# A change to a kernel

A Trainium2 kernel in raw Bass. Each change is traced through the code before it is run; then its result is given, and at the end why.

## The inputs

From the reference program:

~~~python
D_MODEL = 1024
BATCH = 1
SEQ = 512
DEPTH = 1
HEAD_DIM = 64
ROPE_DIM = HEAD_DIM // 4
ROPE_THETA = 500000.0
DIFF_HEADS = 4
DIFF_V_DIM = 2 * HEAD_DIM
NSA_HEADS = 8
NSA_KV_HEADS = 2
NSA_GROUP = NSA_HEADS // NSA_KV_HEADS
N_BRANCH = 3
CMP_BLOCK = 32
CMP_STRIDE = 16
CMP_HIDDEN = 4 * HEAD_DIM
SEL_BLOCK = 64
SEL_TOP_N = 16
WINDOW = 512
D_FF = 2816
Q_BLOCK = 128
SEL_Q_CHUNK = 64
MIX_WIDTH = DIFF_HEADS * DIFF_V_DIM + NSA_HEADS * HEAD_DIM
IN_SIZES = (DIFF_HEADS * 2 * HEAD_DIM, DIFF_HEADS * 2 * HEAD_DIM, DIFF_HEADS * DIFF_V_DIM,
            NSA_HEADS * HEAD_DIM) + (NSA_KV_HEADS * HEAD_DIM,) * 6 + (NSA_HEADS * N_BRANCH,)
IN_WIDTH = sum(IN_SIZES)
EPS = 1e-6
NEG_INF = -1e30
FORCE_SCORE = 1e9
DEPTH_2 = 2
N_MEM = 256
MIX_WIDTH_2 = D_MODEL
MEM_HEADS = 4
MEM_WIDTH = MEM_HEADS * HEAD_DIM
MAIN_WIDTH = MIX_WIDTH_2 - MEM_WIDTH
SB_HEADS = MAIN_WIDTH // HEAD_DIM
CONV_WIDTH = 3
D_FF_2 = -(-8 * D_MODEL // (3 * 256)) * 256
N_A_LAYERS = DEPTH_2 // 2
def setup_inputs(seed=0):
    out = dict(first_inputs(seed))
    for name, value in second_inputs(seed + 1).items():
        if name != "x":
            out[name + "_2"] = value
    return out
def setup_inputs(seed=0):
    import zlib
    import numpy as np
    out = dict(_drawn_inputs(seed))
    spreads = {}
    factors = {'lambda_k1': 8.0,
     'lambda_q2': 8.0,
     'cmp_pe_k': 8.0,
     'mix_norm_2': 3.147,
     'kv_norm_2': 37.273,
     'ffn_norm_2': 4.401,
     'mem_norm_2': 8.0,
     'final_norm_2': 8.23}
    for name, (base, spread) in spreads.items():
        noise = np.random.default_rng([zlib.crc32(name.encode()), seed]).standard_normal(out[name].shape)
        drawn = base * np.exp(spread * noise) if base else spread * noise
        out[name] = jnp.asarray(drawn.astype(out[name].dtype))
    for name, factor in factors.items():
        out[name] = (out[name] * factor).astype(out[name].dtype)
    return out
~~~

## The kernel

This version passes the check below. Parts that the changes do not touch are left out, as marked.

~~~python
from contextlib import ExitStack
import numpy as np
import concourse.bass as bass
from concourse import mybir
P = 128
S = 512
NT = S // P
D = 1024
KC = D // P
FF = 2816
FC = FF // P
M = 256
DH = 64
# ... lines 14 to 16 left out
NCMP = 31
# ... lines 18 to 20 left out
RING = 4
LOADS = RING // 2
PARTS = [("gu0", 2 * FC), ("down0", FC), ("mem0", 4),
         ("proj1", 31), ("out1", 8), ("gu1", 2 * FC), ("down1", FC), ("mem1", 4),
         ("projA", 20), ("outA", 8), ("gu2", 2 * FC), ("down2", FC),
         ("projB", 8), ("kv", 12), ("outB", 8), ("gu3", 2 * FC), ("down3", FC)]
# ... lines 27 to 33 left out
GAINS = ["mem", "ff1_pre", "ff1_post", "mix_pre", "mix_post", "ff2_pre", "ff2_post",
         "mixA", "ffnA", "kv", "mixB", "ffnB", "final"]
GCOL = {g: KC * i for i, g in enumerate(GAINS)}
# ... lines 37 to 42 left out
K_ONE, K_NEG, K_TRI, K_ID, K_COS, K_SIN, K_ROW = 0, 128, 256, 384, 512, 1024, 1536
NCONST = K_ROW + 32
B_ID, B_CAUSAL, B_STRICT, B_CMP = 0, 128, 256, 384
NCONSTB = B_CMP + NT * 32
# ... lines 47 to 53 stand in the diff
    NIDX[_name], SQ0[_name], ADD0[_name] = _i, _q, _a
    _q += _n
    _a += max(_n - 1, 0) - LAST_ALONE.get(_name, 0)
PROJ = {
# ... lines 58 to 68 left out
MEM_SLOTS = {"mixA": tuple(range(5, 16)), "mixB": (4, 5, 6, 7, 9, 10, 11, 12, 13, 14, 15)}
# ... lines 70 to 84 left out
OUT_ORDER = {"out1": tuple(range(KC)), "outA": (0, 1, 2, 3, 4, 6, 7, 5), "outB": (6, 7, 0, 1, 2, 3, 4, 5)}
# ... lines 86 to 115 left out
XU = {n: i for i, n in enumerate(["mixA", "ffnA", "mixB", "ffnB"])}
# ... lines 117 to 152 left out
def number_quads():
    plans, s, q, e, o = {}, 0, 0, 0, 0
    for part in ("mix1", "mixA", "mixB"):
        plans[part] = attention_quads(part)
        for x in plans[part]:
            x["q"], x["e"], x["o"] = q, e, o
            for m, y in enumerate(x["members"]):
# ... lines 160 to 171 left out
TILE_END = {t: n for n, t in enumerate(t for t, x in enumerate(ATT["mix1"]) if x["end"] and t >= 4)}
LAG_C = 2
MIX_AHEAD = 7
SCORES_AT = {-3: ((0, 1), (2,)), -2: ((3,), (4,)), -1: ((5,), (6,))}
EXPS_AT = {-3: (0, 1, 2), -2: (3, 4), -1: (5, 6)}
# ... lines 177 to 186 stand in the diff
POOL_X_AT = 3
X_ON_DVE = {"down0": tuple(range(KC)), "out1": (0, 1), "down1": tuple(range(KC))}
Y_ORDER = {"down0": (5, 6, 7, 0, 1, 2, 3, 4), "down1": (5, 6, 7, 0, 1, 2, 3, 4)}
XBANK = (0, 1, 2, 3, 4, 7, 5, 6)
LASTX = (0, 0, KC - 1, KC - 1)
SIDE = {"ff1": 2, "proj1": 2, "ff2": 3, "projA": 2, "ffnA": 2, "projB": 2, "kv": 2, "ffnB": 2}
SSQ_AT = {"ff1": 4, "proj1": 3, "ff2": 4, "projA": 3, "ffnA": 3, "projB": 3, "ffnB": 3}
# ... lines 194 to 197 left out
def program(nc, xT, memT, wstream, small, consts, constsb, out):
    F, R, BF = mybir.dt.float32, mybir.dt.float32r, mybir.dt.bfloat16
    ALU, ACT, AX = mybir.AluOpType, mybir.ActivationFunctionType, mybir.AxisListType
    ctx = ExitStack()
    with ctx:
        def sb(name, shape, dt=F):
            return ctx.enter_context(nc.sbuf_tensor(name, shape, dt))
        def sem(name):
            return ctx.enter_context(nc.semaphore(name))
        X = sb("X", [P, KC, S])
        XH = sb("XH", [P, KC, S], R)
        XL = sb("XL", [P, KC, S], R)
        W = sb("WORK", [P, FC, S])
        RAW = sb("RAW", [P, RING, D])
        WH = sb("WH", [P, RING, KC, P], R)
        WL = sb("WL", [P, RING, KC, P], R)
        HH = sb("HH", [P, 2, S], R)
        HL = sb("HL", [P, 2, S], R)
        RSTD = sb("RSTD", [P, S])
        LNV = sb("LNV", [P, S])
        SQ = sb("SQ", [P, 2, S])
        TMP = sb("TMP", [P, 2, S])
        Y0 = sb("Y0", [P, S])
        SUMS = sb("SUMS", [P, 2, P], R)
        ACC = sb("ACC", [P, S])
        PB = sb("PB", [P, 4, S])
        PT = sb("PT", [P, 2, S])
        CST = sb("CST", [P, NCONST])
        CSB = sb("CSB", [P, NCONSTB], BF)
# ... lines 227 to 234 left out
        HID = sb("HID", [P, 2, 2, 2 * NCMP])
        KCT = sb("KCT", [P, 32])
        VC = sb("VC", [32, P])
        EPSB = sb("EPSB", [P, 1])
        RSTDM = sb("RSTDM", [P, M])
        LT = sb("LT", [P, 2, S])
        PS = ctx.enter_context(nc.psum_tensor("PS", [P, 8, S], F))
        Q = W
# ... lines 243 to 248 left out
        ESLOT = [PT[:, 0, :], PT[:, 1, :], TMP[:, 0, :], TMP[:, 1, :]]
        PSLOT = [PB[:, m, :] for m in range(4)] + [W[:, 20, :], W[:, 21, :], Y0[:, :], ACC[:, :]]
        Z = W[:, 16:20, :].rearrange("p a b -> p (a b)").rearrange("p (t c) -> p t c", t=2)[:, :, 0:S + 2]
        BH = HH[:, :, :].rearrange("p a b -> p (a b)")[:, 0:16 * 2 * NCMP].rearrange("p (l n) -> p l n", l=16)
        BL = HL[:, :, :].rearrange("p a b -> p (a b)")[:, 0:16 * 2 * NCMP].rearrange("p (l n) -> p l n", l=16)
        BT = PT[:, :, :].rearrange("p a b -> p (a b)")[:, 0:16 * 2 * NCMP]
        ONES, NEGS, TRI = CST[:, K_ONE:K_ONE + P], CST[:, K_NEG:K_NEG + P], CST[:, K_TRI:K_TRI + P]
        IDF = CST[:, K_ID:K_ID + P]
# ... lines 257 to 260 left out
        MEM_V = [W[:, 5, j * M:(j + 1) * M] for j in range(2)]
        YC = {k: W[:, 7 + k, :] for k in (5, 6, 7)}
        CSB_IN = W[:, 8:10, :].rearrange("p a b -> p (a b)")[:, 0:NCONSTB]
# ... lines 264 to 270 stand in the diff
                return XH[:, c, r], XL[:, c, r]
            return XH[:, k, 0:cols], XL[:, k, 0:cols]
        def gain(name, k):
            return SM[:, GCOL[name] + k:GCOL[name] + k + 1]
# ... lines 275 to 290 left out
        sq_ready = sem("sq_ready")
        sq_added = sem("sq_added")
        ssq_done = sem("ssq_done")
        ln_done = sem("ln_done")
        rstd_ready = sem("rstd_ready")
# ... lines 296 to 298 left out
        x_ready = sem("x_ready")
# ... lines 300 to 304 left out
        hk_ready = sem("hk_ready")
        last_hi, last_ready = sem("last_hi"), sem("last_ready")
        y_done = sem("y_done")
# ... lines 308 to 334 left out
        sb_qk, sb_clip, sb_exp, sb_ln = sem("sb_qk"), sem("sb_clip"), sem("sb_exp"), sem("sb_ln")
        sb_l, sb_hi, sb_lo = sem("sb_l"), sem("sb_hi"), sem("sb_lo")
        sb_tri, sb_a, sb_pv, sb_o = sem("sb_tri"), sem("sb_a"), sem("sb_pv"), sem("sb_o")
# ... lines 338 to 343 stand in the diff
        SBSTEPS = [(2 * c + r, j) for c in range(6) for j in range(NT - 1, -1, -1) for r in range(2)]
        def y_wait(eng, part, k):
            if part.startswith("out"):
                eng.wait_ge(unit_done, U0[part] + k + 1)
                return
            n = Y_ORDER[part].index(k) if part in Y_ORDER else k
            if n < KC - 1:
                eng.wait_ge(y_done, (KC - 1) * int(part[-1]) + n + 1)
            else:
                eng.wait_ge(unit_done, U0[part] + FC)
# ... lines 354 to 367 left out
        def _(sp):
            def load_x(k):
                sp.dma_start(X[:, k, :], xT[:, k * S:(k + 1) * S]).then_inc(x_in[k], 16)
            def load_half(u, h, done):
                cols = slice(h * D // 2, (h + 1) * D // 2)
                sp.dma_start(RAW[:, u, cols], wstream[0][:, u * D:(u + 1) * D][:, cols]).then_inc(done, 16)
            sp.dma_start(SM[:, 0:2 * KC], small[:, 0:2 * KC]).then_inc(gains_in, 16)
# ... lines 375 to 384 left out
            sp.dma_start(SM[:, 2 * KC:NSMALL], small[:, 2 * KC:NSMALL]).then_inc(small_in, 16)
            for s in range(1, LOADS):
                sp.dma_start(RAW[:, 2 * s:2 * s + 2, :].rearrange("p a b -> p (a b)"),
                             wstream[s]).then_inc(loaded[s], 16)
            sp.dma_start(CST[:, :], consts).then_inc(consts_in, 16)
            sp.dma_start(CSB_IN, constsb).then_inc(consts_in, 16)
            with sp.Fori(1, NLOAD // RING) as i:
                for s in range(LOADS):
                    sp.wait_ge(split_ready, i * RING + (2 * s + 2 - RING))
# ... lines 394 to 403 stand in the diff
                s = v % RING
                pool.wait_ge(hi_done, v + 1 if i is None else i * RING + (v + 1))
                pool.tensor_tensor(WL[:, s, :, :].rearrange("p a b -> p (a b)"), RAW[:, s, :],
                                   WH[:, s, :, :].rearrange("p a b -> p (a b)").bitcast(F),
# ... lines 408 to 420 left out
            def update_x(part):
                for k in range(KC):
# ... lines 423 to 425 left out
                    pool.tensor_tensor(X[:, k, :], X[:, k, :], TMP[:, k % 2, :],
                                       ALU.add).then_inc(xp_ready, 1)
            def low_softplus(a, b):
                for t, (h, j) in list(enumerate(SBSTEPS))[a:b]:
                    w = S - j * P
                    pool.wait_ge(sb_hi, t + 1)
                    pool.tensor_tensor(XL[:, t % 8, sb_cols(t, w)], LSLOT[t % 4][:, 0:w],
                                       XH[:, t % 8, sb_cols(t, w)].bitcast(F),
                                       ALU.subtract).then_inc(sb_lo, 1)
            for u, h in ((0, 0), (1, 0), (0, 1), (1, 1)):
                part = slice(h * KC // 2, (h + 1) * KC // 2)
                pool.wait_ge(hi_done if h else half_hi, u + 1)
                ins = pool.tensor_tensor(WL[:, u, part, :].rearrange("p a b -> p (a b)"),
                                         RAW[:, u, h * D // 2:(h + 1) * D // 2],
                                         WH[:, u, part, :].rearrange("p a b -> p (a b)").bitcast(F), ALU.subtract)
                ins.then_inc(split_ready if h else half_lo, 1)
            split_units(2, U0["gu1"] + POOL_X_AT)
            update_x("out1")
            split_units(U0["gu1"] + POOL_X_AT, U0["outB"] + 2)
            low_softplus(0, 8)
# ... lines 446 to 459 stand in the diff
                if v >= NLOAD:
                    return
                n = 16 * (v // RING + 1)
                act.wait_ge(loaded[(v // 2) % LOADS], n if i is None else i * 16 + n)
                act.activation(WH[:, v % RING, :, :].rearrange("p a b -> p (a b)"), RAW[:, v % RING, :],
                               ACT.Copy).then_inc(hi_done, 1)
# ... lines 466 to 469 left out
            def round_x(src, gain_name, ready, chunks=range(KC)):
                for k in chunks:
                    ready(k)
                    act.activation(split_x(gain_name, k)[0], src(k), ACT.Copy, scale=gain(gain_name, k)
                                   ).then_inc(xh_ready, 1)
            def squares(name, src, n, ready=None, after=None):
                for k in range(n):
                    if ready:
                        ready(k)
                    if k >= 2:
                        act.wait_ge(sq_added, ADD0[name] + max(k - 2, 1))
                    act.activation(SQ[:, k % 2, :], src(k), ACT.Square).then_inc(sq_ready, 1)
                    if after:
                        after(k)
            def rstd(name, n, bank, dst=None, cols=S):
                act.wait_ge(ssq_done, NIDX[name] + 1)
                ln = LNV[:, :] if dst is None else dst
                act.activation(ln, PS[:, bank, 0:cols], ACT.Ln, bias=EPSB[:, 0:1],
                               scale=1.0 / (n * P)).then_inc(ln_done, 1)
                act.wait_ge(ln_done, NIDX[name] + 1)
                act.activation(RSTD[:, :] if dst is None else dst, ln, ACT.Exp,
                               scale=-0.5).then_inc(rstd_ready, 1)
            def rstd_mem():
                rstd("mem", KC, 6, RSTDM[:, :], M)
            def mem_split(l, n):
                if n == 0:
                    act.wait_ge(hk_ready, (FC - 1) * l + 8)
# ... lines 497 to 502 left out
                elif n == 6 and l == 0:
                    act.activation(MEM_SQ, MEM_IN, ACT.Square).then_inc(mem_sq, 1)
            def pre_norm(name, ready, before_last=None, chunks=range(KC), after=None, late=None):
                def x(k):
                    return X[:, k, :]
# ... lines 508 to 511 left out
                round_x(x, name, wait, chunks)
# ... lines 513 to 516 left out
            def pre_norm_mem(name, part, mem):
                n = KC * POSTS_MEM.index(mem)
                def copy_back(k):
                    act.wait_ge(xn_ready, KC * XN["proj1" if mem == "mem0" else "projA"] + k + 1)
                    act.activation(X[:, k, :], PS[:, XBANK[k], :], ACT.Copy).then_inc(xc_done, 1)
                def y_returns(k):
                    if k > 5:
                        act.wait_ge(taken, JOBS[mem][2 * (k - 6) + 1]["t"] + 1)
                    act.activation(PS[:, XBANK[k], :], YC[k], ACT.Copy).then_inc(y_back, 1)
# ... lines 526 to 548 left out
            def post_norm(name, part):
                def ready(k):
# ... lines 551 to 572 left out
            def x_updated(stage):
                return lambda k: act.wait_ge(x_ready, KC * XU[stage] + k + 1)
            def x_normed(part):
                return lambda k: x_wait(act, part, k)
            def xh_left(part, stage):
                def ready(k):
# ... lines 579 to 585 left out
            def gate_up(l):
                u0 = U0[f"gu{l}"]
# ... lines 588 to 610 left out
            def down(l):
                u0 = U0[f"down{l}"]
# ... lines 613 to 778 left out
            def next_input(part, closed):
                if part == "projA":
                    chunks = OUT_ORDER["outA"][6:7] if closed else OUT_ORDER["outA"][0:6]
                elif part == "projB":
                    chunks = (KC - 1,) if closed else range(KC - 1)
# ... lines 784 to 800 left out
            def round_half(u, h, done):
                part = slice(h * KC // 2, (h + 1) * KC // 2)
                act.wait_ge(done, 16)
                act.activation(WH[:, u, part, :].rearrange("p a b -> p (a b)"),
                               RAW[:, u, h * D // 2:(h + 1) * D // 2], ACT.Copy).then_inc(hi_done if h else half_hi, 1)
# ... lines 806 to 815 left out
            act.activation(LAM[:, 2:4], PS[:, 6, 0:2], ACT.Exp).then_inc(lam_exp, 1)
            act.activation(SUMS[:, :, :].rearrange("p a b -> p (a b)"), CST[:, K_NEG:K_NEG + 2 * P],
                           ACT.Copy).then_inc(sums_ready, 1)
# ... lines 819 to 841 left out
            pre_norm("mixB", x_updated("ffnA"), lambda: refill("down2", 2, FC - 2))
# ... lines 843 to 845 left out
            def sb_weights(t):
# ... lines 847 to 850 left out
                act.activation(ASLOT[t % 4][:, 0:w], PS[:, t % SBANKS, 0:w], ACT.Exp).then_inc(sb_a, 1)
# ... lines 852 to 859 left out
                    act.wait_ge(o_taken, 10 + k - 5))
            refill("outB", KC - 1)
            pre_norm("ffnB", xh_left("outB", "mixB"))
# ... lines 863 to 899 stand in the diff
                have(u, i)
                for k in range(KC):
                    if k == 5 and middle:
# ... lines 903 to 905 left out
                    mm = three(PS[:, bank, 0:cols], WH[:, u % RING, k, :], WL[:, u % RING, k, :],
                               *split_x(stage, k, cols), k == 0, k == KC - 1)
                    if release and k < KC - 1:
                        mm.then_inc(xh_used, 1)
                mm.then_inc(unit_done, 1)
            def highs_first(units, stage):
                for u, _ in units:
                    have(u)
                for k in range(KC):
                    xh, xl = split_x(stage, k)
                    pe.wait_ge(xh_ready, KC * XN[stage] + k + 1)
                    for u, bank in units:
                        if k == 0 and bank:
                            pe.wait_ge(y_kept, bank)
                        pe.matmul(PS[:, bank, :], WH[:, u % RING, k, :], xh, start=k == 0, stop=False)
                        pe.matmul(PS[:, bank, :], WL[:, u % RING, k, :], xh, start=False, stop=False)
                    pe.wait_ge(xn_ready, KC * XN[stage] + k + 1)
                    for u, bank in units:
                        mm = pe.matmul(PS[:, bank, :], WH[:, u % RING, k, :], xl, start=False, stop=k == KC - 1)
                        if k == KC - 1:
                            mm.then_inc(unit_done, 1)
            def side_by_side(units, stage, alone=0, join=0, copied=None):
# ... lines 928 to 932 left out
                for n, (k, (u, bank)) in enumerate(steps):
# ... lines 934 to 948 left out
                    mm = three(PS[:, bank, :], WH[:, u % RING, k, :], WL[:, u % RING, k, :],
                               *split_x(stage, k), k == 0, k == KC - 1)
                    if k == KC - 1:
                        mm.then_inc(unit_done, 1)
            def mem_units(part, norm):
                copied = 3 * POSTS_MEM.index(part)
                if part == "mem0":
                    pe.wait_ge(y_copied, 2)
                    pe.wait_ge(mem_sum, 1)
                    pe.matmul(PS[:, 6, 0:M], ONES, MEM_ACC, start=True, stop=True).then_inc(ssq_done, 1)
                for j, x in enumerate(JOBS[part]):
# ... lines 960 to 967 left out
                    for k in range(KC):
                        mm = three(PS[:, 5 + j // 2, (j % 2) * M:(j % 2 + 1) * M], WH[:, u % RING, k, :],
# ... lines 970 to 973 left out
                    mm.then_inc(unit_done, 1)
            def ssq(name, bank):
                if name.startswith("sub"):
                    pe.wait_ge(sq_ready, SQ0[name] + 1)
                    src = SQ[:, 0, :]
                else:
                    pe.wait_ge(sq_added, ADD0[name] + KC - 1 - LAST_ALONE.get(name, 0))
                    src = ACC[:, :]
                if name in LAST_ALONE:
                    pe.matmul(PS[:, bank, :], ONES, src, start=True, stop=False)
                    for k in range(KC - LAST_ALONE[name], KC):
                        pe.wait_ge(sq_ready, SQ0[name] + k + 1)
                        mm = pe.matmul(PS[:, bank, :], ONES, SQ[:, k % 2, :], start=False, stop=k == KC - 1)
                    mm.then_inc(ssq_done, 1)
                    return
                pe.matmul(PS[:, bank, :], ONES, src, start=True, stop=True).then_inc(ssq_done, 1)
            def gate_up(l, stage):
                u0 = U0[f"gu{l}"]
# ... lines 992 to 1001 left out
                if l == 0:
                    pe.wait_ge(lam_prod, 1)
                    pe.matmul(PS[:, 6, 0:2], ONES, LAM[:, 0:2], start=True, stop=True).then_inc(lam_sum, 1)
# ... lines 1005 to 1012 left out
                for j in range(2):
                    features(u0 + 2 * (FC - 1) + j, 2 * ((FC - 1) % 2) + j, stage)
            def down(l):
                u0 = U0[f"down{l}"]
                def step(k, order=range(KC), i=None):
                    u = u0 + k
                    have(u, i)
                    n = (FC - 1) * l + k + 1
                    pe.wait_ge(hk_ready, n if i is None else i * RING + n)
                    for c in order:
                        if k == 0 and c == 0:
                            pe.wait_ge(gu_free, FC * (l + 1))
                        mm = three(PS[:, c, :], WH[:, u % RING, c, :], WL[:, u % RING, c, :],
                                   HH[:, k % 2, :], HL[:, k % 2, :], k == 0, False)
                    mm.then_inc(unit_done, 1)
                step(0, (4, 5, 6, 7, 0, 1, 2, 3))
                step(1)
                with pe.Fori(0, (FC - 2) // RING - 1) as i:
                    for s in range(RING):
                        step(2 + s, i=i)
                for k in range(FC - RING, FC - 2):
# ... lines 1034 to 1039 stand in the diff
                        if not 0 <= n < KC:
                            continue
                        bank = order[n]
                        if k == FC - 1:
                            if n == 0:
                                pe.wait_ge(last_ready, l + 1)
                            hi, lo = XH[:, LASTX[l], :], XL[:, LASTX[l], :]
                        else:
                            if n == 0:
                                pe.wait_ge(hk_ready, (FC - 1) * (l + 1))
                            hi, lo = HH[:, k % 2, :], HL[:, k % 2, :]
                        mm = three(PS[:, bank, :], WH[:, (u0 + k) % RING, bank, :],
                                   WL[:, (u0 + k) % RING, bank, :], hi, lo, False, k == FC - 1)
                        if n == KC - 1:
# ... lines 1054 to 1059 stand in the diff
                if x["kind"] == "sv" and x["j"] < 2:
                    pe.wait_ge(pt_ready, ATT["mixB"][-1]["e"] + ATT["mixB"][-1]["blocks"])
                if x["clear"]:
                    pe.wait_ge(turned, x["clear"])
                turned_in = MEM_V[x["j"] % 2] if x["kind"] == "mv" else SQ[:, f % 2, :]
                for t in range(2 if x["kind"] == "mv" else NT):
                    mm = pe.transpose(PS[:, flip_bank(x), t * P:(t + 1) * P], turned_in[:, t * P:(t + 1) * P], IDF)
                mm.then_inc(flipped, 1)
            def compress(x):
                kv, t, u = int(x["kind"] == "w1v"), x["j"], x["u"]
                have(u)
                if t == 0:
# ... lines 1072 to 1074 left out
                    else:
                        pe.wait_ge(rstd_ready, NIDX["mix_pre"] + 1)
                for n in range(4):
                    l = 4 * t + n
                    o = PS[0:2 * NCMP, 6, 0:256]
                    wh, wl = (w[:, u % RING, 2 * n:2 * n + 2, :].rearrange("p a b -> p (a b)")
# ... lines 1081 to 1083 left out
                    mm = pe.matmul(o, BH[:, l, :], wl, start=False, stop=l == 15)
                mm.then_inc(unit_done, 1)
            def compressed():
# ... lines 1087 to 1093 left out
                for g in range(NG):
                    n = slice(g * NCMP, (g + 1) * NCMP)
                    for hc in range(2):
                        mm = pe.matmul(PS[0:NCMP, 7, g * DH:(g + 1) * DH], HID[:, 1, hc, n], w2[:, 1, hc, :],
                                       start=hc == 0, stop=hc == 1)
                mm.then_inc(cmp_done, 1)
            def hidden_turned(kv):
                pe.wait_ge(hid_raw, kv + 1)
                for hc in range(2):
                    mm = pe.transpose(PS[:, 7, hc * DH:hc * DH + 2 * NCMP],
                                      Y0[0:2 * NCMP, hc * P:(hc + 1) * P], IDF[0:2 * NCMP, 0:2 * NCMP])
                mm.then_inc(hid_turned, 1)
# ... lines 1106 to 1114 left out
            def sb_strict(t):
                pe.matmul(PS[:, t % SBANKS, 0:P], IDB, CSB[:, B_STRICT:B_STRICT + P], start=False, stop=False,
                          skip_group_check=True).then_inc(sb_qk, 1)
            def sb_tail(t):
# ... lines 1119 to 1122 left out
                for n in range(NT - j):
                    col, width, m = n * P, w - n * P, SUMS[:, 1 if n == 0 else 0, :]
                    for part in (XH, XL):
                        mm = pe.matmul(bank[:, col:w], m, part[:, (t - 2 * n) % 8, sb_cols(t - 2 * n, width)], start=False,
# ... lines 1127 to 1210 left out
            def two_scores(part, ys):
# ... lines 1212 to 1216 left out
                for y in ys:
# ... lines 1218 to 1227 left out
                    mm = pe.matmul(PS[:, score_bank(y), 0:n], Q[r, c, i * P:(i + 1) * P], k, start=True,
# ... lines 1229 to 1233 left out
                for y in ys:
                    i = y["tile"]
                    if kind == "cmp":
                        mm = pe.matmul(PS[:, y["s"] % 4, 0:n], IDB, CSB[:, B_CMP + 32 * i:B_CMP + 32 * i + n],
                                       start=False, stop=True)
                    else:
                        mm = pe.matmul(PS[:, y["s"] % 4, n - P:n], IDB, CSB[:, B_CAUSAL:B_CAUSAL + P],
# ... lines 1241 to 1253 left out
            def transposes(x, b):
# ... lines 1255 to 1259 left out
                for y in x["members"]:
# ... lines 1261 to 1267 left out
                    mm = pe.transpose(PS[0:kp, 4 + e % 2, n * P:(n + 1) * P], src[:, b * P:b * P + kp], IDF)
                mm.then_inc(tr_done, 1)
            def values(part, x, b):
# ... lines 1271 to 1287 left out
                for g in range(2):
# ... lines 1289 to 1298 left out
                    mm = pe.matmul(o, v, PT[0:kp, e % 2, g * w:(g + 1) * w], start=start, stop=stop,
                                   skip_group_check=True)
# ... lines 1301 to 1326 left out
            def output(part, stage):
                order = OUT_ORDER[part]
                for units in ((0, 1), (2,), (3,), (4,), (5,), (6,), (7,)):
                    for j in units:
                        have(U0[part] + j)
                    for n, k in enumerate(order):
# ... lines 1333 to 1335 left out
                        for j in units:
                            u = U0[part] + j
                            mm = three(PS[:, j, :], WH[:, u % RING, k, :], WL[:, u % RING, k, :],
                                       XH[:, k, :], XL[:, k, :], n == 0, n == KC - 1)
                            if n == KC - 1:
                                mm.then_inc(unit_done, 1)
                            elif part != "out1" and j == KC - 1:
                                mm.then_inc(xh_used, 1)
# ... lines 1344 to 1354 left out
            pe.wait_ge(ln_done, NIDX["mix_post"] + 1)
# ... lines 1356 to 1380 left out
                    pe.wait_ge(sb_a, t - LAG_V + 2)
                    sb_values(t - LAG_V)
                    sb_values(t + 1 - LAG_V)
# ... lines 1384 to 1399 stand in the diff
            def chain(ins):
                chained[0] += 1
                ins.then_inc(dve_chain, 1)
                dve.wait_ge(dve_chain, chained[0])
            def low(stage, name, k, src):
                dve.wait_ge(xh_ready, KC * XN[stage] + k + 1)
                hi, lo = split_x(stage, k)
                dve.scalar_tensor_tensor(lo, src, gain(name, k), hi.bitcast(F),
                                         ALU.mult, ALU.subtract).then_inc(xn_ready, 1)
            def add_squares(name, chunks=range(1, KC)):
                for k in chunks:
                    if k >= KC - LAST_ALONE.get(name, 0):
                        continue
                    dve.wait_ge(sq_ready, SQ0[name] + k + 1)
                    if k >= 2:
                        dve.wait_ge(sq_added, ADD0[name] + k - 1)
                    dve.tensor_tensor(ACC[:, :], SQ[:, 0, :] if k == 1 else ACC[:, :],
                                      SQ[:, k % 2, :], ALU.add).then_inc(sq_added, 1)
            def low_o(stage, chunks):
                for k in chunks:
# ... lines 1420 to 1422 left out
            def gate_up(l):
                u0 = U0[f"gu{l}"]
                dve.wait_ge(rstd_ready, NIDX[PRE[l]] + 1)
                def step(f, i=None):
# ... lines 1427 to 1432 left out
                    dve.tensor_tensor(TMP[:, s, :], RSTD[:, :], PS[:, bank, :], ALU.mult).then_inc(g_scaled, 1)
                    dve.wait_ge(unit_done, u + 1)
                    dve.tensor_tensor(Y0[:, :], RSTD[:, :], PS[:, bank + 1, :], ALU.mult).then_inc(gu_free, 1)
                    dve.wait_ge(gu_free, n)
                    dve.wait_ge(silu_done, n)
                    dve.tensor_tensor(h, SQ[:, s, :], Y0[:, :], ALU.mult).then_inc(h_ready, 1)
# ... lines 1439 to 1445 left out
                for k in range(2):
                    dve.wait_ge(hk_hi, (FC - 1) * l + k + 1)
                    dve.tensor_tensor(HL[:, k, :], W[:, k, :], HH[:, k, :].bitcast(F),
                                      ALU.subtract).then_inc(hk_ready, 1)
                step(FC - 2)
                step(FC - 1)
            def down(l):
                dve.wait_ge(last_hi, l + 1)
                dve.tensor_tensor(XL[:, LASTX[l], :], W[:, FC - 1, :], XH[:, LASTX[l], :].bitcast(F),
                                  ALU.subtract).then_inc(last_ready, 1)
                turns = FC // 2 - (5 if l < 2 else 2)
                with dve.Fori(0, turns) as i:
                    for s in range(2):
                        dve.wait_ge(hk_hi, i * 2 + ((FC - 1) * l + s + 3))
                        dve.tensor_tensor(HL[:, s, :],
                                          W[:, bass.ds(i * 2 + (s + 2), 1), :].rearrange("p a b -> p (a b)"),
                                          HH[:, s, :].bitcast(F), ALU.subtract).then_inc(hk_ready, 1)
# ... lines 1463 to 1723 left out
            def scale(y):
# ... lines 1725 to 1774 left out
            def low_tile(n):
                i = TILE_ORDER[n]
                dve.wait_ge(xh_ready, KC * XN["out1"] + 4 + n + 1)
                dve.tensor_tensor(XL[:, 4:8, i * P:(i + 1) * P], W[:, 4:8, i * P:(i + 1) * P],
                                  XH[:, 4:8, i * P:(i + 1) * P].bitcast(F), ALU.subtract).then_inc(xn_ready, 1)
            def finish_heads(t):
# ... lines 1781 to 1784 left out
                if 0 <= h < 4:
                    dve.wait_ge(rstd_ready, NIDX[f"sub{h}"] + 1)
                    chain(dve.scalar_tensor_tensor(W[:, h, :], W[:, h, :], SM[:, C_SUB:C_SUB + 1], RSTD[:, :],
                                                   ALU.mult, ALU.mult))
                    dve.tensor_scalar(W[:, h, :], W[:, h, :], 1.0 - LAMBDA_INIT, None,
                                      ALU.mult).then_inc(sub_ready, 1)
# ... lines 1791 to 1793 left out
            dve.memset(EPSB[:, :], EPS).then_inc(eps_set, 1)
# ... lines 1795 to 1797 left out
            dve.tensor_tensor(LAM[:, 0:2], SM[:, C_LAM:C_LAM + 2], SM[:, C_LAM + 2:C_LAM + 4],
                              ALU.mult).then_inc(lam_prod, 1)
# ... lines 1800 to 1819 left out
            post("mix_post", "out1", "ff2", "ff2_pre")
# ... lines 1821 to 1835 left out
            low_o("outB", OUT_ORDER["outB"][0:4])
            sb_take(5)
            low_o("outB", OUT_ORDER["outB"][4:8])
# ... lines 1839 to 1860 stand in the diff
MEM_BY = {"proj1": "mem0", "projA": "mem1"}
def column_units(w):
    n = w.shape[1] // P
# ... lines 1864 to 1958 left out
~~~

## The check

Each version is built for the chip and then run in the instruction-level simulator with its race detector on. The run must end, and the outputs must be finite and agree with the reference within bounds. A version can fail by a data race, a semaphore race, a deadlock, NaN or inf, wrong values, a read of memory that it has not written, or a refusal by the build. The simulator fills memory that was never written with NaN and refuses most reads of bytes that still belong to an earlier tile.

## Change 1, to the kernel above

~~~diff
--- before.py
+++ after.py
@@ -47,7 +47,7 @@
 NORMS = [("ff1_pre", KC), ("mem", 0), ("ff1_post", KC), ("mix_pre", KC),
          ("sub0", 1), ("sub1", 1), ("sub2", 1), ("sub3", 1), ("mix_post", KC), ("ff2_pre", KC),
          ("ff2_post", KC), ("mixA", KC), ("ffnA", KC), ("mixB", KC), ("ffnB", KC), ("final", KC)]
-LAST_ALONE = {"mix_post": 1, "final": 3}
+LAST_ALONE = {"mix_post": 1}
 NIDX, SQ0, ADD0 = {}, {}, {}
 _q = _a = 0
 for _i, (_name, _n) in enumerate(NORMS):
@@ -177,10 +177,11 @@
 ON_POOL = (0, 1, 2)
 TOKENS = (slice(0, S // 2), slice(S // 2, S))
 ALL = slice(0, S)
-DVE_LAST = tuple((k, cols) for cols in TOKENS for k in (3, 4, 5, 6)) + ((7, ALL),)
-STORES_LAST = ((3, 1, TOKENS[0], 1), (4, 2, TOKENS[0], 3), (6, 1, TOKENS[0], 4),
-               (3, 2, TOKENS[1], 6), (5, 2, TOKENS[1], 8), (7, 1, ALL, 9))
-POOL_LAST = ((0, TOKENS[0]), (1, TOKENS[0]), (0, TOKENS[1]), (1, TOKENS[1]), (2, ALL))
+ON_DVE = (3, 4, 5, 6, 7)
+STORES_0 = ((3, 2, 2), (5, 3, 5))
+STORES_1 = ((3, 2, 7), (5, 2, 9), (7, 1, 10))
+SUMMED = (KC, KC - 2)
+ROOT_AT, SUM_AT, SCALE_AT = 4, 3, 5
 WARM = 12
 WARM_FIRST = 15
 HID_TURN = [("kw", 0), ("nq", 2)]
@@ -264,7 +265,7 @@
         IDB = CSB[:, B_ID:B_ID + P]
         ZEROS = LT[:, 0, :].bitcast(BF)
         YK = (None, PT[:, 0, :], PT[:, 1, :])
-        LAST_SQ = (TMP[:, 0, :], TMP[:, 1, :], Y0[:, :])
+        LAST_SQ = (SQ[:, 0, :], SQ[:, 1, :], TMP[:, 0, :], TMP[:, 1, :])
         def split_x(stage, k, cols=S):
             if stage.startswith("mem"):
                 c, r = 4 + k // 2, slice((k % 2) * M, (k % 2 + 1) * M)
@@ -338,6 +339,9 @@
         sums_ready = sem("sums_ready")
         out_ready, stored = sem("out_ready"), sem("stored")
         out_gained, out_root, out_pool = sem("out_gained"), sem("out_root"), sem("out_pool")
+        end_sq, end_added = sem("end_sq"), sem("end_added")
+        def end_part(k, h):
+            return (1 if k == 0 else (KC - 1) * h + k + 1), (ALL if k == 0 else TOKENS[h])
         def sb_cols(t, width):
             at = (t // 8 % 2) * (P, 2 * P, 0, 0)[t % 8 // 2]
             return slice(at, at + width)
@@ -394,10 +398,17 @@
                     sp.dma_start(RAW[:, 2 * s:2 * s + 2, :].rearrange("p a b -> p (a b)"),
                                  wstream[bass.ds(i * LOADS + s, 1)].rearrange("o p n -> (o p) n")
                                  ).then_inc(loaded[s], 16)
-            for k, n, cols, ready in STORES_LAST:
+            def store_rows(k, n, cols):
+                sp.dma_start(out[:, k:k + n, cols], W[:, k:k + n, cols]).then_inc(stored, 16)
+            for k, n, ready in STORES_0:
                 sp.wait_ge(out_ready, ready)
-                sp.dma_start(out[:, k:k + n, cols], W[:, k:k + n, cols]).then_inc(stored, 16)
-            sp.wait_ge(stored, 16 * (len(STORES_LAST) + len(ON_POOL)))
+                store_rows(k, n, TOKENS[0])
+            sp.wait_ge(out_pool, len(ON_POOL))
+            store_rows(0, len(ON_POOL), TOKENS[0])
+            for k, n, ready in STORES_1:
+                sp.wait_ge(out_ready, ready)
+                store_rows(k, n, TOKENS[1])
+            sp.wait_ge(stored, 16 * (len(STORES_0) + 1 + len(STORES_1) + 2))
         @block.gpsimd
         def _(pool):
             def split_unit(v, i=None):
@@ -446,14 +457,24 @@
             split_units(U0["outB"] + 2, U0["outB"] + RING)
             low_softplus(8, len(SBSTEPS))
             split_units(U0["outB"] + RING, NLOAD)
-            k = KC - LAST_ALONE["final"] - 1
-            pool.wait_ge(sq_ready, SQ0["final"] + k + 1)
-            pool.wait_ge(sq_added, ADD0["final"] + k - 1)
-            pool.tensor_tensor(ACC[:, :], ACC[:, :], SQ[:, k % 2, :], ALU.add).then_inc(sq_added, 1)
-            for k, cols in POOL_LAST:
-                pool.wait_ge(out_root, 1 if cols == TOKENS[0] else 2)
-                pool.wait_ge(out_gained, k + 1)
-                pool.tensor_tensor(W[:, k, cols], W[:, k, cols], RSTD[:, cols], ALU.mult).then_inc(out_pool, 1)
+            def add_square(k, h):
+                cols = TOKENS[h]
+                pool.wait_ge(end_sq, end_part(k, h)[0])
+                if k > 1:
+                    pool.wait_ge(end_added, (KC - 1) * h + k - 1)
+                pool.tensor_tensor(ACC[:, cols], LAST_SQ[0][:, cols] if k == 1 else ACC[:, cols],
+                                   LAST_SQ[k % 4][:, cols], ALU.add).then_inc(end_added, 1)
+            def scale_rows(h):
+                cols = TOKENS[h]
+                pool.wait_ge(out_root, h + 1)
+                for k in ON_POOL:
+                    pool.wait_ge(out_gained, k + 1 if h == 0 or k == 0 else len(ON_POOL) + k)
+                    pool.tensor_tensor(W[:, k, cols], W[:, k, cols], RSTD[:, cols], ALU.mult).then_inc(out_pool, 1)
+            for h in range(2):
+                for k in range(1, SUMMED[h]):
+                    add_square(k, h)
+            for h in range(2):
+                scale_rows(h)
         @block.scalar
         def _(act):
             def round_unit(v, i=None):
@@ -863,37 +884,39 @@
             gate_up(3)
             down(3)
             tables()
-            x = x_updated("ffnB")
-            for k in range(KC - LAST_ALONE["final"]):
-                x(k)
-                if k >= 2:
-                    act.wait_ge(sq_added, ADD0["final"] + max(k - 2, 1))
-                act.activation(SQ[:, k % 2, :], X[:, k, :], ACT.Square).then_inc(sq_ready, 1)
-                if k - 1 in ON_POOL:
-                    act.activation(W[:, k - 1, :], X[:, k - 1, :], ACT.Copy, scale=gain("final", k - 1)
+            def end_square(k, h):
+                n, cols = end_part(k, h)
+                act.wait_ge(x_ready, KC * XU["ffnB"] + n)
+                if k >= 4:
+                    act.wait_ge(end_added, (KC - 1) * h + max(k - 4, 1))
+                act.activation(LAST_SQ[k % 4][:, cols], X[:, k, cols], ACT.Square).then_inc(end_sq, 1)
+                if k in ON_POOL:
+                    act.activation(W[:, k, cols], X[:, k, cols], ACT.Copy, scale=gain("final", k)
                                    ).then_inc(out_gained, 1)
-            for k in (5, 6):
-                x(k)
-                act.activation(LAST_SQ[k - 5], X[:, k, :], ACT.Square).then_inc(sq_ready, 1)
-            for h, cols in enumerate(TOKENS):
-                x(7 + h)
-                act.activation(LAST_SQ[2][:, cols], X[:, 7, cols], ACT.Square).then_inc(sq_ready, 1)
-            for h, cols in enumerate(TOKENS):
+            def end_root(h):
+                cols = TOKENS[h]
                 act.wait_ge(ssq_done, NIDX["final"] + h + 1)
                 act.activation(LNV[:, cols], PS[:, h, 0:S // 2], ACT.Ln, bias=EPSB[:, 0:1],
                                scale=1.0 / D).then_inc(ln_done, 1)
                 act.wait_ge(ln_done, NIDX["final"] + h + 1)
-                act.activation(PS[:, 2 + h, 0:S // 2], LNV[:, cols], ACT.Exp, scale=-0.5).then_inc(rstd_ready, 1)
+                act.activation(PS[:, h, 0:S // 2], LNV[:, cols], ACT.Exp, scale=-0.5).then_inc(rstd_ready, 1)
                 act.activation(RSTD[:, cols], LNV[:, cols], ACT.Exp, scale=-0.5).then_inc(out_root, 1)
-            for k in ON_POOL:
-                act.wait_ge(out_pool, k + 3)
-                act.dma_start(out[:, k, :], W[:, k, :]).then_inc(stored, 16)
+            for k in range(KC):
+                end_square(k, 0)
+            for k in range(1, KC):
+                if k == ROOT_AT:
+                    end_root(0)
+                end_square(k, 1)
+            end_root(1)
+            for k, n in ((0, 2), (2, 1)):
+                act.wait_ge(out_pool, len(ON_POOL) + k + n)
+                act.dma_start(out[:, k:k + n, TOKENS[1]], W[:, k:k + n, TOKENS[1]]).then_inc(stored, 16)
         @block.tensor
         def _(pe):
-            def three(o, wh, wl, xh, xl, start, stop):
-                pe.matmul(o, wh, xh, start=start, stop=False)
-                pe.matmul(o, wh, xl, start=False, stop=False)
-                return pe.matmul(o, wl, xh, start=False, stop=stop)
+            def three(o, wh, wl, xh, xl, start, stop, parted=False):
+                pe.matmul(o, wh, xh, start=start, stop=False, skip_group_check=parted)
+                pe.matmul(o, wh, xl, start=False, stop=False, skip_group_check=parted)
+                return pe.matmul(o, wl, xh, start=False, stop=stop, skip_group_check=parted)
             def have(u, i=None):
                 pe.wait_ge(split_ready, u + 1 if i is None else i * RING + (u + 1))
             def features(u, bank, stage, cols=S, first=False, i=None, release=False, middle=None):
@@ -1034,6 +1057,9 @@
                     step(k)
                 for k in (FC - 2, FC - 1):
                     have(u0 + k)
+                if l == 3:
+                    last_pair(u0)
+                    return
                 order = Y_ORDER.get(f"down{l}", range(KC))
                 for c in range(KC + LAG_C):
                     for k, n in ((FC - 2, c), (FC - 1, c - LAG_C)):
@@ -1054,6 +1080,38 @@
                             mm.then_inc(unit_done, 1)
                         elif k == FC - 1:
                             mm.then_inc(y_done, 1)
+            def last_pair(u0):
+                a, b = FC - 2, FC - 1
+                pe.wait_ge(hk_ready, (FC - 1) * 4)
+                pe.wait_ge(last_ready, 4)
+                def rows(c, cols):
+                    three(PS[:, c, cols], WH[:, (u0 + a) % RING, c, :], WL[:, (u0 + a) % RING, c, :],
+                          HH[:, a % 2, cols], HL[:, a % 2, cols], False, False, cols == TOKENS[1])
+                    three(PS[:, c, cols], WH[:, (u0 + b) % RING, c, :], WL[:, (u0 + b) % RING, c, :],
+                          XH[:, LASTX[3], cols], XL[:, LASTX[3], cols], False, True,
+                          cols == TOKENS[1]).then_inc(y_done, 1)
+                def end_ssq(h):
+                    cols = TOKENS[h]
+                    o = PS[:, h, 0:S // 2]
+                    pe.wait_ge(x_ready, KC * XU["ffnB"] + end_part(h, h)[0])
+                    if h:
+                        pe.wait_ge(end_sq, end_part(KC - 2, 1)[0])
+                        pe.matmul(o, ONES, LAST_SQ[(KC - 2) % 4][:, cols], start=True, stop=False)
+                    pe.wait_ge(end_added, (KC - 1) * h + SUMMED[h] - 1)
+                    mm = pe.matmul(o, ONES, ACC[:, cols], start=h == 0, stop=h == 0)
+                    if h:
+                        pe.wait_ge(end_sq, end_part(KC - 1, 1)[0])
+                        mm = pe.matmul(o, ONES, LAST_SQ[(KC - 1) % 4][:, cols], start=False, stop=True)
+                    mm.then_inc(ssq_done, 1)
+                rows(0, ALL)
+                for h in range(2):
+                    for c in range(1, KC):
+                        if h:
+                            pe.wait_ge(x_ready, KC * XU["ffnB"] + end_part(c, 0)[0])
+                        rows(c, TOKENS[h])
+                        if h and c == SUM_AT:
+                            end_ssq(0)
+                end_ssq(1)
             def flip(x):
                 f = x["f"]
                 pe.wait_ge(taken, x["t"] + 1)
@@ -1384,16 +1442,6 @@
             output("outB", "outB")
             gate_up(3, "ffnB")
             down(3)
-            pe.wait_ge(x_ready, KC * XU["ffnB"] + 2)
-            for h, cols in enumerate(TOKENS):
-                o = PS[:, h, 0:S // 2]
-                for j in range(3):
-                    if j == 1:
-                        pe.wait_ge(sq_added, ADD0["final"] + KC - 1 - LAST_ALONE["final"])
-                        pe.matmul(o, ONES, ACC[:, cols], start=False, stop=False)
-                    pe.wait_ge(sq_ready, SQ0["final"] + 6 + j + (h if j == 2 else 0))
-                    mm = pe.matmul(o, ONES, LAST_SQ[j][:, cols], start=j == 0, stop=j == 2)
-                mm.then_inc(ssq_done, 1)
         @block.vector
         def _(dve):
             chained = [0]
@@ -1839,22 +1887,25 @@
             add_y("outB", "ffnB", "ffnB")
             gate_up(3)
             down(3)
+            def end_add(k, h):
+                n, cols = end_part(k, h)
+                dve.wait_ge(y_done, (KC - 1) * 3 + n)
+                dve.tensor_tensor(X[:, k, cols], X[:, k, cols], PS[:, k, cols], ALU.add).then_inc(x_ready, 1)
+            def end_scale(k, h):
+                cols = TOKENS[h]
+                dve.wait_ge(rstd_ready, NIDX["final"] + h + 1)
+                dve.scalar_tensor_tensor(W[:, k, cols], X[:, k, cols], gain("final", k), PS[:, h, 0:S // 2],
+                                         ALU.mult, ALU.mult).then_inc(out_ready, 1)
             for k in range(KC):
-                y_wait(dve, "down3", k)
-                for cols in TOKENS if k == KC - 1 else (ALL,):
-                    dve.tensor_tensor(X[:, k, cols], X[:, k, cols], PS[:, k, cols], ALU.add).then_inc(x_ready, 1)
-                if 2 <= k < KC - LAST_ALONE["final"]:
-                    add_squares("final", chunks=(k - 1,))
-            for k, cols in DVE_LAST:
-                h = 0 if cols == TOKENS[0] else 1
-                dve.wait_ge(rstd_ready, NIDX["final"] + h + 1)
-                if cols == ALL:
-                    dve.scalar_tensor_tensor(W[:, k, :].rearrange("p (h c) -> p h c", h=2),
-                                             X[:, k, :].rearrange("p (h c) -> p h c", h=2), gain("final", k),
-                                             PS[:, 2:4, 0:S // 2], ALU.mult, ALU.mult).then_inc(out_ready, 1)
-                else:
-                    dve.scalar_tensor_tensor(W[:, k, cols], X[:, k, cols], gain("final", k), PS[:, 2 + h, 0:S // 2],
-                                             ALU.mult, ALU.mult).then_inc(out_ready, 1)
+                end_add(k, 0)
+            for k in range(1, KC):
+                end_add(k, 1)
+                if k == SCALE_AT:
+                    end_scale(ON_DVE[0], 0)
+            for k in ON_DVE[1:]:
+                end_scale(k, 0)
+            for k in ON_DVE:
+                end_scale(k, 1)
 PRE = ["ff1_pre", "ff2_pre", "ffnA", "ffnB"]
 POSTS = ["down0", "out1", "down1"]
 POSTS_MEM = ["mem0", "mem1"]
~~~

### Trace

1. The diff, in order.
   - `LAST_ALONE` loses "final". The tail tables become `ON_DVE`, `STORES_0/1`, `SUMMED=(8,6)`, `ROOT_AT=4`, `SUM_AT=3`, `SCALE_AT=5`.
   - `LAST_SQ` becomes four slots: SQ 0/1 and TMP 0/1. New semaphores are `end_sq` and `end_added`, and `end_part` is new.
   - SP: stores are split by token half.
   - Pool: it now does all the square adds in `ACC`, then scales rows 0..2.
   - ACT: squares go by half, with the roots in banks 0 and 1.
   - PE: `three` takes `parted`. `last_pair` replaces the last two units of down3 and holds the sums in banks 0 and 1.
   - DVE: adds and scales go by half.

2. Numbering. `end_part(0,h)` is (1, ALL), `end_part(k,0)` is k+1, and `end_part(k,1)` is 8+k, so it ends at 15. PE `y_done` in down3: `rows(0, ALL)` gives 1, c=1..7 of half 0 give 2..8, and half 1 gives 9..15. DVE waits `(KC - 1) * 3 + n` with base 21, the count left by three earlier downs at 7 each. DVE's order is 0..7, then 1..7, so its n and its `x_ready` increments both run 1..15. The counts agree.

3. Does PE write a bank that DVE is reading? The Trainium skill's PSUM page says two engines in the same bank and quadrant collide even at disjoint columns. In half 1, `pe.wait_ge(x_ready, ... end_part(c, 0)[0])` demands c+1, so DVE has finished half 0 of bank c before PE touches its upper columns. In half 0, DVE reads bank k only after `y_done` k+1, and PE has moved to bank k+1. No overlap is found.

4. Do the upper columns still accumulate? Steps 0..19 wrote whole banks, the first with start, so the written bits are set on all 512 columns. Between half 0 and half 1 the only start=True is `end_ssq(0)` in bank 0, whose rows were finished by `rows(0, ALL)`. Bits in banks 4..7 survive, so `start=False` adds. `end_ssq(1)` starts in bank 1 after all rows are issued. For group bookkeeping, half 0 closes with stop=True and half 1 passes `skip_group_check=True`, a flag also used in `values` and `sb_strict`. Nothing printed shows a refusal.

5. Reuse of bank 0 and bank 1. `end_ssq(0)` waits x_ready base+1: DVE has read bank 0. `end_ssq(1)` waits base+9, which is DVE's add(1,1), the last raw read of bank 1. ACT's Ln reads the bank after `ssq_done`, Exp overwrites the same columns after `ln_done`, and DVE reads after `rstd_ready`. PE does not return to bank 0 after the sum. While ACT works in bank 0, PE is in banks 4..7 and then 1, and DVE adds come from 4..7. Any DVE add still running on bank 1, 2 or 3 touches a bank ACT leaves alone. ACT writes fp32 to PSUM, which is legal.

6. Square slots. Half 0: k=4 waits end_added 1 (add k=1 has read slots 0 and 1), k=5 waits 1, k=6 waits 2, k=7 waits 3. Each is the add that read the overwritten slot. Half 1: k=1..3 write upper columns of slots 1..3, unused so far in this tail. Slot 0's upper half holds square 0 from ALL, and k=4 half 0 writes only T0. k=4 half 1 waits 7+1=8, the add that reads slot 0 T1; k=5 waits 8, k=6 waits 9, k=7 waits 10. Slots are safe.

7. Earlier owners of SQ and TMP. gate_up(3) has DVE read SQ and ACT read TMP. ACT's first square waits x_ready base+1, behind y_done, hk_ready, `hk_hi` and h_ready, hence behind every such read. The same chain covers RSTD's gate_up readers and the W chunks that the gained copies overwrite; DVE's low parts of W feed hk_ready/last_ready, which `last_pair` awaits at 84 and 4.

8. Pool adds. k=1 waits end_sq 2 (or 9), reading `LAST_SQ[0]` and slot 1. For k>1 it waits end_added 7h+k-1, the preceding add, so the ACC read-after-write is ordered. Half 0 gives 1..7 and half 1 gives 8..12. PE waits 7 for h=0 and 7+5=12 for h=1. Half 1's squares 6 and 7 go direct from slots 2 and 3 after end_sq 14 and 15. Squares 0..5 plus 6 and 7 make all eight, and half 0 has eight in ACC. The sums are complete.

9. Could the engines lock?
   - PE stops at c=3 for end_added 7. That needs the half-0 squares (x_ready 8), which need y_done 8, already issued, and Pool, which does half 0 first.
   - ACT runs half-1 squares 1..3, needing y_done 9..11. PE issues `rows(3)` before the sum, so these arrive.
   - ACT then takes `end_root(0)`, needing ssq_done, which needs nothing later from ACT.
   - DVE's `end_scale(3, 0)` follows add(5,1) and needs only root 0. Its add(6,1) and add(7,1) follow.
   - Pool finishes 12 adds before scaling; add (5,1) needs ACT square 5, which needs end_added 8.
   No cycle appears.

10. DVE reading its own X. `end_scale(k,0)` waits rstd_ready +1, which stands behind end_sq 8 and so x_ready 8. The half-1 scale stands behind end_sq 15 and x_ready 15. A semaphore path therefore orders the same-engine read-after-write.

11. Pool scaling. `out_gained` counts: k=0 is 1, k=1 is 2, k=2 is 3, then half-1 k=1 is 4 and k=2 is 5. Pool waits 1, 2, 3, then 1, 3+1=4, 3+2=5. `out_root` h+1 follows the RSTD write of that half. RSTD halves are disjoint.

12. Stores. out_ready: rows 3..7 T0 are 1..5; T1 are 6..10. SP waits 2 and 5, then 7, 9, 10. SP waits out_pool 3 for rows 0..2 T0. ACT waits 3+0+2=5, then 6. DMAs number 2+1+3+2=8, and the final wait is 16*8=128. Every row and half is stored once. `stored` is awaited only at its full total.

13. Removed pieces. `unit_done` no longer counts down3's last two units. Of its printed waiters, only `y_wait` on down3 chunk 7 needed them, and that call is removed. Ring reuse needs units four back, and these are the last in PARTS. HH for unit 20 awaits an older unit. "final" is last in NORMS, so its SQ0/ADD0 change shifts nobody. Omitted uses of removed names cannot be checked.

14. Operands. Row slices of 256 columns are within one bank, `LAST_SQ` and ACC are fp32 SBUF for Pool, and Pool never touches PSUM. No SBUF is added.

15. Weighing. Every count matched and no fault was found. The riskiest new access is PE writing upper columns of bank c after DVE read its lower half, closed by the `x_ready` wait on `end_part(c, 0)`. A residual doubt is the group check on half-bank closes, which `parted` addresses. The forecast is a pass.

Verdict before the run: it passes the check (chance of passing: 88 in 100).

### Result

The version passed the check. It also gave the right result on a Trainium2 chip.

## Why change 1 passed

A near version failed with a data race:

~~~text
PsumBankConflict: PSUM bank conflict (core 0): PE WRITE(PS) and the earlier DVE READ(PS) both use PSUM bank 1, partitions 0-31, and nothing orders them: the earlier instruction is DVE instruction #1291 and engine PE is only synchronized with DVE instructions through #1289.
Prior Instruction I-12813 : DVE TensorTensor wait:S[y_done]>=23 out=[dt.float32@X_set+512:[[4096, 128], [1, 256]]] in=[dt.float32@X_set+512:[[4096, 128], [1, 256]], dt.float32@PS_set+512:[[4096, 128], [1, 256]]] op=AluOpType.add  update:S[x_ready]++1
[cut]
~~~

From that version to this one (the hunks that bear on the fault; one other is left out):

~~~diff
--- before.py
+++ after.py
@@ -897,8 +897,8 @@
                 cols = TOKENS[h]
                 act.wait_ge(ssq_done, NIDX["final"] + h + 1)
-                act.activation(LNV[:, cols], PS[:, 0, cols], ACT.Ln, bias=EPSB[:, 0:1],
+                act.activation(LNV[:, cols], PS[:, h, 0:S // 2], ACT.Ln, bias=EPSB[:, 0:1],
                                scale=1.0 / D).then_inc(ln_done, 1)
                 act.wait_ge(ln_done, NIDX["final"] + h + 1)
-                act.activation(PS[:, 0, cols], LNV[:, cols], ACT.Exp, scale=-0.5).then_inc(rstd_ready, 1)
+                act.activation(PS[:, h, 0:S // 2], LNV[:, cols], ACT.Exp, scale=-0.5).then_inc(rstd_ready, 1)
                 act.activation(RSTD[:, cols], LNV[:, cols], ACT.Exp, scale=-0.5).then_inc(out_root, 1)
             for k in range(KC):
@@ -1087,11 +1087,12 @@
                 def rows(c, cols):
                     three(PS[:, c, cols], WH[:, (u0 + a) % RING, c, :], WL[:, (u0 + a) % RING, c, :],
-                          HH[:, a % 2, cols], HL[:, a % 2, cols], False, False)
+                          HH[:, a % 2, cols], HL[:, a % 2, cols], False, False, cols == TOKENS[1])
                     three(PS[:, c, cols], WH[:, (u0 + b) % RING, c, :], WL[:, (u0 + b) % RING, c, :],
-                          XH[:, LASTX[3], cols], XL[:, LASTX[3], cols], False, True).then_inc(y_done, 1)
+                          XH[:, LASTX[3], cols], XL[:, LASTX[3], cols], False, True,
+                          cols == TOKENS[1]).then_inc(y_done, 1)
                 def end_ssq(h):
                     cols = TOKENS[h]
-                    o = PS[:, 0, cols]
-                    pe.wait_ge(x_ready, KC * XU["ffnB"] + 1)
+                    o = PS[:, h, 0:S // 2]
+                    pe.wait_ge(x_ready, KC * XU["ffnB"] + end_part(h, h)[0])
                     if h:
                         pe.wait_ge(end_sq, end_part(KC - 2, 1)[0])
@@ -1106,4 +1107,6 @@
                 for h in range(2):
                     for c in range(1, KC):
+                        if h:
+                            pe.wait_ge(x_ready, KC * XU["ffnB"] + end_part(c, 0)[0])
                         rows(c, TOKENS[h])
                         if h and c == SUM_AT:
@@ -1892,5 +1895,5 @@
                 cols = TOKENS[h]
                 dve.wait_ge(rstd_ready, NIDX["final"] + h + 1)
-                dve.scalar_tensor_tensor(W[:, k, cols], X[:, k, cols], gain("final", k), PS[:, 0, cols],
+                dve.scalar_tensor_tensor(W[:, k, cols], X[:, k, cols], gain("final", k), PS[:, h, 0:S // 2],
                                          ALU.mult, ALU.mult).then_inc(out_ready, 1)
             for k in range(KC):
~~~

The easiest break is the second half of `last_pair`. There PE returns to banks 1 to 7, whose lower columns DVE reads in `end_add(k, 0)`. The columns are disjoint, but the bank and quadrants are the same, and the skill's PSUM page counts that as a collision between two engines. The line that holds is `pe.wait_ge(x_ready, KC * XU["ffnB"] + end_part(c, 0)[0])` before `rows(c, TOKENS[h])`. For bank 1 it waits for count 2, which DVE's add on chunk 1 raises when it completes.

The near version lacks that wait. Its message names a DVE add that waits `S[y_done]>=23`, which is 21 + 2, so it is `end_add(1, 0)`, instruction #1291. PE is synchronized only through #1289. The message does not print the PE instruction, but it is very likely the first matmul of `rows(1, TOKENS[1])`, since the near version's sums wrote only bank 0.

Of the other edits, some pass `skip_group_check` for the second half's rows, and the rest put each half's sum and root in bank `h`. In the near version `end_ssq(1)` wrote bank 0, where DVE's half-0 scales read. That was likely a second conflict (not run). In bank 1 the wait on `end_part(h, h)[0]`, count 9, follows DVE's last add there. The rule comes from the message and the skill page.

The trace in hindsight. The forecast was right. Step 3 decided it: it named the bank conflict at disjoint columns and quoted the wait that the near version lacks. Step 5 closed the sums in banks 0 and 1. The recount gives adds 1 to 7 and 8 to 12, PE waits of 7 and 12, and 8 stores making 128. The pass settles the doubt in steps 4 and 15 about the group check with `skip_group_check`. Step 7 rested partly on left-out lines for who reads `TMP` in `gate_up`, and step 13 on left-out uses of removed names. The pass agrees with both.

To carry over. When a change splits a PSUM bank's columns between passes, check that PE's return to the bank waits for the other engine's read of the first part, because conflicts are judged by bank and quadrant, not by columns. Check the same for any sum or root placed in a bank that other engines still read.
